# A change to a kernel

A Trainium2 kernel in raw Bass. Each change is traced through the code before it is run; then its result is given, and at the end why.

## The inputs

From the reference program:

~~~python
D_MODEL = 2048
BATCH = 1
SEQ = 256
DEPTH = 2
N_MIXERS = 2
ROPE_THETA = 500000.0
NORM_EPS = 1e-6
BLOCK = 128
POS_OFFSET_MAX = 1024
NEG_INF = -1e30
MLA_HEADS = 16
MLA_Q_RANK = 512
MLA_KV_RANK = 512
MLA_NOPE = 128
MLA_ROPE = 64
MLA_V = 128
MLA_WIDTH = MLA_HEADS * MLA_V
MLA_IN = MLA_Q_RANK + MLA_KV_RANK + MLA_ROPE + MLA_WIDTH
SWA_Q_HEADS = 32
SWA_KV_HEADS = 4
SWA_GROUP = SWA_Q_HEADS // SWA_KV_HEADS
SWA_HEAD_DIM = 64
SWA_WINDOW = 128
SWA_ROPE_DIM = SWA_HEAD_DIM // 4
SWA_WIDTH = SWA_Q_HEADS * SWA_HEAD_DIM
SWA_KV_WIDTH = SWA_KV_HEADS * SWA_HEAD_DIM
SWA_IN = SWA_WIDTH + 2 * SWA_KV_WIDTH + SWA_WIDTH
N_MLA = (DEPTH + 1) // 2
N_SWA = DEPTH // 2
DEPTH_2 = 1
MIX_WIDTH = D_MODEL
ATTN_HEAD_DIM = 128
ATTN_WIDTH = MIX_WIDTH // 2
ATTN_HEADS = ATTN_WIDTH // ATTN_HEAD_DIM
MOBA_BLOCK = 256
MOBA_TOPK = 3
MOBA_QCHUNK = 32
REL_BUCKETS = 32
REL_MAX_DIST = 128
SSM_WIDTH = MIX_WIDTH - ATTN_WIDTH
SSM_HEAD_DIM = 64
SSM_HEADS = SSM_WIDTH // SSM_HEAD_DIM
def setup_inputs(seed=0):
    out = dict(first_inputs(seed))
    for name, value in second_inputs(seed + 1).items():
        if name != "x":
            out[name + "_2"] = value
    return out
def setup_inputs(seed=0):
    import zlib
    import numpy as np
    out = dict(_drawn_inputs(seed))
    spreads = {}
    factors = {'mla_q_norm': 6.856,
     'mla_kv_norm': 4.163,
     'swa_sinks': 2.814,
     'ssm_conv_b_2': 2.707,
     'ssm_norm_w_2': 3.454,
     'ln_mix_post_2': 3.477,
     'ln_ffn_pre_2': 3.283,
     'ffn_conv_b_2': 3.521,
     'ln_ffn_post_2': 4.87}
    for name, (base, spread) in spreads.items():
        noise = np.random.default_rng([zlib.crc32(name.encode()), seed]).standard_normal(out[name].shape)
        drawn = base * np.exp(spread * noise) if base else spread * noise
        out[name] = jnp.asarray(drawn.astype(out[name].dtype))
    for name, factor in factors.items():
        out[name] = (out[name] * factor).astype(out[name].dtype)
    return out
~~~

## The kernel

This version passes the check below. Parts that the changes do not touch are left out, as marked.

~~~python
import math
from contextlib import ExitStack
import numpy as np
import concourse.bass as bass
from concourse import mybir
F32 = mybir.dt.float32
F32R = mybir.dt.float32r
I32 = mybir.dt.int32
ALU = mybir.AluOpType
ACT = mybir.ActivationFunctionType
AX = mybir.AxisListType
P = 128
SEQ = 256
TT = SEQ // P
D = 2048
DC = D // P
EPS = 1e-6
# ... lines 18 to 48 left out
T_OUT = T_MOBA + 16 * 4
T_UP = T_OUT + 32
# ... lines 51 to 53 left out
GROUPS_OUT = (2, 6, 10)
# ... lines 55 to 58 left out
    at = [at for first, at in FIRST_IN if tile >= first][-1]
# ... lines 60 to 67 left out
TURN_BANKS = (tuple(range(8)), (4, 5, 6, 7, 4, 5, 6, 7), (4, 5, 6, 7, 4, 5, 6, 7), (4, 5, 6, 7, 2, 3, 4, 5))
# ... lines 69 to 76 left out
V_LN0, V_LN1, V_QN, V_KVN, V_MIX, V_FFN, V_SSMN, V_XB = 0, 16, 32, 36, 40, 56, 72, 80
V_SLOT0 = 92
def shape_constants():
    c = np.zeros((P, C_ALL), np.float32)
    c[:, C_ID:C_ID + P] = np.eye(P)
    for base, rot in ((C_RMLA, ROPE_D), (C_RSWA, SWA_ROPE)):
        half = rot // 2
# ... lines 84 to 93 left out
    for col, rot in ((0, ROPE_D), (1, SWA_ROPE)):
# ... lines 95 to 120 left out
class Chain:
    def __init__(self, sem, eng):
        self.sem, self.eng, self.base, self.off, self.loop = sem, eng, 0, 0, 0
# ... lines 124 to 128 left out
    def done(self, ins):
        ins.then_inc(self.sem, 1)
        self.off += 1
        at = self.base + self.off
        self.eng.wait_ge(self.sem, at if not self.loop else at + self.i * self.loop)
def program(nc, a, out, toeplitz):
# ... lines 135 to 138 left out
    def sem(name):
        return persistent.enter_context(nc.semaphore(name))
    with ctx:
# ... lines 142 to 145 left out
        nx = sb("nx", [P, TT, D])
        hTh = sb("hT_high", [P, DC, SEQ], F32R)
        hTl = sb("hT_low", [P, DC, SEQ], F32R)
# ... lines 149 to 154 left out
        ss = sb("sum_squares", [P, 4])
        rstd = sb("rstd", [P, 4])
        nhalf = sb("minus_half", [P, 4])
# ... lines 158 to 162 left out
        gbc = sb("gain_rows", [P, D])
        xst = gbc[:, :].rearrange("p (t n) -> p t n", t=TT)
        small = sb("small", [P, 64])
        sq = sb("group_squares", [P, TT, 4])
# ... lines 167 to 249 left out
        ups = sb("up_scaled", [P, 2, 2, SEQ])
# ... lines 251 to 253 left out
        bank = [ctx.enter_context(nc.psum_tensor(f"bank{b}", [P, 512], F32)) for b in range(4)]
# ... lines 255 to 257 left out
        banks = [bank[0][:, :], bank[1][:, :], bank[2][:, :], bank[3][:, :], sc[:, 0, :], sc[:, 1, :],
                 b6[:, :], b7[:, :]]
# ... lines 260 to 275 left out
        row_loads = [(0, V_LN0, a["layer_norm"]), (0, V_QN, a["q_norm"]), (0, V_KVN, a["kv_norm"]),
                     (0, V_MIX, a["ln_mix_pre"]), (0, V_FFN, a["ln_ffn_pre"]), (0, V_SSMN, a["ssm_norm"]),
                     (0, V_XB, a["conv_b"]), (1, 0, a["conv_w"]), (2, 0, a["ffn_b"])]
        row_loads += [(3 + k, 0, a["ffn_w"][88 * k:88 * (k + 1), :]) for k in range(3)]
        N_ROWS = len(row_loads)
        raw_loaded = [sem(f"raw_loaded{s}") for s in range(SLOTS)]
        high_made, low_made, tiles_used = sem("high_made"), sem("low_made"), sem("tiles_used")
        consts_in, ident_in, vec_in, rows_in = sem("consts_in"), sem("ident_in"), sem("vec_in"), sem("rows_in")
        rows_in_act, masks_made = sem("rows_in_act"), sem("masks_made")
        x_in = [sem("x_in0"), sem("x_in1")]
        gain_in, bias_out, bias_in, stored = sem("gain_in"), sem("bias_out"), sem("bias_in"), sem("stored")
# ... lines 287 to 293 stand in the diff
        c_ss, c_rstd, c_scaled = sem("c_ss"), sem("c_rstd"), sem("c_scaled")
        c_tr, c_hh, c_hl = sem("c_tr"), sem("c_hh"), sem("c_hl")
        kr_done = sem("kr_done")
        dve_chain, act_chain, pool_chain = sem("dve_chain"), sem("act_chain"), sem("pool_chain")
        def names(prefix, *what):
            return {w: sem(f"{prefix}_{w}") for w in what}
        pair = ("s_ready", "nb_ready", "exp_done", "p_ready", "pt_ready", "pt0_sb", "pt1_sb", "o_ready",
                "y32_done", "y_split")
# ... lines 302 to 305 left out
        sm = names("ssm", "xr", "conv_in", "conv", "tanh", "xbc", "cb_done", "dt_exp", "dt_ln", "dt_x", "acs", "cols", "rb_cleared", "xs_psum",
                   "xs_out", "cb_psum", "acs_out", "bcast", "seg", "exp", "m_ready", "y_psum", "y_out",
                   "gated", "ss", "rstd", "yn", "y_tr", "y_high", "y_low")
        ff = names("ffn", "ups", "acc", "taps", "gelu", "hidden", "split", "sq", "rs", "scaled", "first_rows", "fin")
        ACT_TAIL = (0, 1, 4, 5, 2, 3, 6, 7)
        DVE_TAIL = (4, 5, 0, 1, 3, 2, 7, 6)
        def start(eng, *groups):
            for st, produced in groups:
                for name in produced.split():
                    eng.sem_inc(st[name], 1)
# ... lines 316 to 319 left out
        def _(sp):
# ... lines 321 to 385 left out
            for b in range(8):
                sp.wait_ge(ff["fin"], b + 1)
# ... lines 388 to 392 left out
        def _(pe):
            start(pe, (ml, "s_ready pt_ready o_ready"), (sw, "s_ready pt_ready o_ready"),
                  (mb, "s_ready pt_ready o_ready"))
            def ready(tile, i=0, n=0):
                pe.wait_ge(low_made, tile + 1 + i * n)
            def block_b(to, w, cols, chunk, act_h, act_l, first, last):
                h, l = cols(whi(*w)), cols(wlo(*w))
                nc.tensor.matmul(to, h, act_h[:, chunk, :], start=first, stop=False, skip_group_check=True)
                nc.tensor.matmul(to, h, act_l[:, chunk, :], start=False, stop=False, skip_group_check=True)
                return nc.tensor.matmul(to, l, act_h[:, chunk, :], start=False, stop=last, skip_group_check=True)
# ... lines 403 to 408 left out
            def span(first, n):
                return lambda w: w[:, first:first + n]
            def tile_b(tile, outs, chunks, per, act_h, act_l, first_chunk, last_chunk, i=0, n=0, offs=None):
                ready(tile, i, n)
                for at, chunk in enumerate(chunks):
                    for b, to in enumerate(outs):
                        last = block_b(to, (tile, i, n), span(at * per + b * P, P), chunk, act_h, act_l,
                                       chunk == first_chunk and b % 2 == 0, chunk == last_chunk)
                last.then_inc(tiles_used, 1)
            def tile_a(tile, outs, chunks, per, act_h, act_l, first_chunk, last_chunk, i=0, n=0, clear=(True, True)):
                ready(tile, i, n)
                for at, chunk in enumerate(chunks):
                    for t, to in enumerate(outs):
                        last = block_a(to, (tile, i, n), span(at * per, per), chunk, t, act_h, act_l,
                                       chunk == first_chunk and clear[t], chunk == last_chunk)
                last.then_inc(tiles_used, 1)
            def f32mm(to, lhsT, rhs, start=True, stop=True):
                return nc.tensor.matmul(to, lhsT, rhs, start=start, stop=stop, skip_group_check=True)
            def flip(to, rows_in_):
                return nc.tensor.transpose(to, rows_in_, ident)
            def transpose_rows():
                for b in range(8):
                    pe.wait_ge(nx_done, b // 2 + 1)
                    wait(pe, nx_done1, b // 2)
                    for c in range(2):
                        for t in range(TT):
                            last = flip(banks[b][:, c * SEQ + t * P:c * SEQ + (t + 1) * P],
# ... lines 436 to 445 stand in the diff
                        for t in range(TT):
                            last = flip(to[:, c * SEQ + t * P:c * SEQ + (t + 1) * P],
                                        src[:, t, (2 * b + c) * P:(2 * b + c + 1) * P])
                    last.then_inc(tr_done, 1)
            def roots_as_row(k, to, ones, diag):
                pe.wait_ge(diag_done, k)
                for t in range(TT):
                    last = f32mm(to[:, t * P:(t + 1) * P], ones, diag[:, t, :])
                last.then_inc(r_psum, 1)
            def out_tile(tile, g, j):
                u = g % 2
                tile_a(tile, [banks[2 * u], banks[2 * u + 1]], (2 * j, 2 * j + 1), 512, yTh, yTl, 0, DC - 1)
            def last_groups(tile, done_before, turned=None):
                for g in range(2, 4):
                    pe.wait_ge(groups_out, done_before + g - 1)
# ... lines 461 to 489 left out
            for g in range(2):
                for j in range(8):
                    if g == 0:
                        pe.wait_ge(hl_done, max(j + 1, 2))
# ... lines 494 to 499 left out
            pe.wait_ge(groups_out, 1)
# ... lines 501 to 514 left out
            def mla_step(i, project, attend):
# ... lines 516 to 533 left out
                if project:
# ... lines 535 to 537 left out
                    for j in range(2):
                        ready(T_MLA + gated_first + j, i, n)
                        for at in range(2):
                            chunk = 2 * j + at
# ... lines 542 to 545 left out
                        last.then_inc(tiles_used, 1)
# ... lines 547 to 550 left out
                    for j in range(2):
                        ready(T_MLA + gated_first + 2 + j, i, n)
                        for at in range(2):
                            chunk = 2 * j + at
# ... lines 555 to 563 left out
                        last.then_inc(tiles_used, 1)
# ... lines 565 to 622 left out
            def swa_scores(i, m):
# ... lines 624 to 626 left out
                for first, q, nk in ((0, 0, P), (P, 1, SEQ)):
                    for h in range(2):
                        half = slice(64 * h, 64 * h + 64)
# ... lines 630 to 729 left out
            def xbc_step(i):
                for u in range(2):
                    pe.wait_ge(sm["xr"], i * 2 + (u + 1))
                    for j in range(4):
                        if isinstance(i, int) and u == 0:
                            if j == 1:
                                turn_mix(3)
                            pe.wait_ge(hl_done, 16 + 2 * j + 2)
# ... lines 738 to 747 left out
            last.then_inc(tiles_used, 1)
# ... lines 749 to 778 left out
            def ssm_columns():
# ... lines 780 to 785 left out
                last.then_inc(sm["cols"], 1)
# ... lines 787 to 865 left out
                    ssm_turned()
                    after(pe, mb["y_split"], 4)
                    tiles(6, 7)
                    for b in range(4):
                        pe.wait_ge(sm["y_low"], b + 1)
                        tiles(8 + 2 * b, 9 + 2 * b)
            moba_step(0, True, False)
            with pe.Fori(1, 4) as i:
# ... lines 874 to 882 stand in the diff
                    for half in range(2):
# ... lines 884 to 901 stand in the diff
            pe.wait_ge(ff["ups"], UP_GROUPS + 1)
            def down_step(i):
                for j in range(8):
                    chunk, half = j % 4, j // 4
                    if j in (0, 2):
                        pe.wait_ge(ff["split"], i * 2 + (j // 2 + 1))
                    if j == 4:
                        pe.wait_ge(ff["ups"], UP_GROUPS + 2)
                    ready(T_DOWN + j, i, 8)
                    for t in range(TT):
                        last = down_rows(i, j, t)
                    last.then_inc(tiles_used, 1)
            def down_rows(i, j, t):
                chunk, half = j % 4, j // 4
                wh, wl = whi(T_DOWN + j, i, 8), wlo(T_DOWN + j, i, 8)
                ah = hidh[:, chunk // 2, chunk % 2, t * P:(t + 1) * P]
                al = hidl[:, chunk // 2, chunk % 2, t * P:(t + 1) * P]
                for k in range(2):
                    to = banks[4 * t + 2 * half + k]
                    first = isinstance(i, int) and i == 0 and chunk == 0
                    w = slice(k * 512, (k + 1) * 512)
# ... lines 923 to 926 left out
            def last_down_step(i):
                for j in range(4):
                    if j in (0, 2):
                        pe.wait_ge(ff["split"], i * 2 + (j // 2 + 1))
# ... lines 931 to 933 left out
                    last.then_inc(tiles_used, 1)
# ... lines 935 to 937 left out
                last.then_inc(ff["first_rows"], 1)
                for j in range(4, 8):
                    down_rows(i, j, 1).then_inc(tiles_used, 1)
# ... lines 941 to 945 left out
        def _(act):
# ... lines 947 to 950 left out
            def split(tile, i=0, n=0):
                tile += LEAD
                s = tile % SLOTS
                act.wait_ge(raw_loaded[s], 16 * (tile // SLOTS + 1) + i * (n // SLOTS * 16))
                if tile >= SLOTS:
                    act.wait_ge(tiles_used, tile - SLOTS + 1 + i * n)
                nc.scalar.copy(whi(tile, i, n), raw[s][:, :]).then_inc(high_made, 1)
            squared = [0]
            def group_squares(g, src, to, sums):
                cols = slice(g * 512, (g + 1) * 512)
                wait(act, sq_done, squared[0])
# ... lines 962 to 965 left out
                last.then_inc(sq_done, 1)
            in_prob = prob[:, :, 0:SEQ], pT[:, :, 0:SEQ]
            def in_hidden_input(t, cols):
                return hTh[:, 8 * t:8 * t + 8, :].rearrange("p c n -> p (c n)")[:, cols]
            def normalise1(count):
                act.wait_ge(rstd_done, count)
                for g in range(1, 4):
                    cols = slice(g * 512, (g + 1) * 512)
                    nc.scalar.activation(nx[:, 1, cols], x[:, 1, cols], ACT.Copy, scale=rstd[:, 1:2]).then_inc(nx_done1, 1)
            def out_projection(tile, order, done_before, first, k, col, with_gain):
                ends = [order.index((0, 7)), order.index((1, 7)), 23, 31]
                for n in range(first - 1, 32 + LEAD):
                    if first <= n < 32:
                        split(tile + n)
                    if n in TURN_AT:
                        chunks_high(k, col, TURN_AT[n])
                    for g in range(4):
                        if n == ends[g] + LEAD:
                            act.wait_ge(groups_out, done_before + g + 1)
                            group_squares(g, x, in_prob, sq)
                            if with_gain:
                                act.wait_ge(gained, g + 1)
                                group_squares(g, nx, in_prob, sq_gained)
            def out_projection_squared(tile, order, first):
                ends = [order.index((0, 7)), order.index((1, 7)), 23, 31]
                for n in range(first - 1, 32):
                    if first <= n:
                        split(tile + n)
                    for g in range(4):
                        if n == ends[g]:
# ... lines 996 to 1005 stand in the diff
                                                    banks[TURN_BANKS[k][b]][:, c * SEQ:(c + 1) * SEQ], ACT.Copy,
                                                    scale=colv[:, 0, col + 2 * b + c:col + 2 * b + c + 1])
                    last.then_inc(hh_done, 1)
            def exponentials(st, p, scale, from_):
                after(act, st["nb_ready"], p + 1)
                if from_ is sc:
                    after(act, st["pt_ready"], p)
                for h in range(2):
                    nc.scalar.activation(prob[:, h, 0:P], from_[:, h, 0:P], ACT.Exp, bias=nb[:, 0, h:h + 1], scale=scale,
                                         accum_out=rs[:, 0, h:h + 1])
                    last = nc.scalar.activation(prob[:, h, P:384], from_[:, h, P:384], ACT.Exp, bias=nb[:, 1, h:h + 1],
                                                scale=scale, accum_out=rs[:, 1, h:h + 1])
# ... lines 1018 to 1022 left out
            def sines(k, co, si):
# ... lines 1024 to 1026 left out
                nc.scalar.activation(co[:, :], turns[:, :], ACT.Sin, scale=-1.0,
# ... lines 1028 to 1034 left out
            last.then_inc(ss_done, 1)
# ... lines 1036 to 1049 left out
            act.wait_ge(groups_out, 1)
# ... lines 1051 to 1054 left out
            act.wait_ge(groups_out, 2)
# ... lines 1056 to 1063 left out
            for b in range(4):
                act.wait_ge(c_tr, b + 1)
                for c in range(2):
                    last = nc.scalar.activation(cTh[:, 2 * b + c, :], c_banks[b][:, c * SEQ:(c + 1) * SEQ], ACT.Copy,
                                                scale=colv[:, 0, V_QN + 2 * b + c:V_QN + 2 * b + c + 1])
                last.then_inc(c_hh, 1)
            def gate_tanh(used, bank=banks[0]):
                act.wait_ge(tiles_used, used)
                nc.scalar.activation(gtan[:, 0:2, :], bank.rearrange("p (h n) -> p h n", h=2), ACT.Tanh,
                                     scale=0.5).then_inc(ml["tanh"], 1)
# ... lines 1074 to 1077 left out
            def mla_step(i, project, attend):
# ... lines 1079 to 1090 left out
                if project:
                    act.wait_ge(tiles_used, T_MLA + gated_first + 2 + i * 8)
# ... lines 1093 to 1103 left out
                if project:
                    act.wait_ge(tiles_used, T_MLA + gated_first + 4 + i * 8)
# ... lines 1106 to 1123 left out
            act.wait_ge(tiles_used, T_KV + 8)
            nc.scalar.copy(kraw[:, :, :], banks[4].rearrange("p (h n) -> p h n", h=2))
            act.wait_ge(rstd_done, 2)
# ... lines 1127 to 1129 left out
            def keys_placed():
                after(act, sw["k_rope"], 1)
                after(act, sw["kz0"], 1)
                for g in range(SWA_KV):
                    for h in range(2):
                        half = slice(64 * h, 64 * h + 64)
                        last = nc.scalar.copy(kz[half, g, h, :], krot[64 * (g % 2):64 * (g % 2) + 64, g // 2, :])
                last.then_inc(sw["kz1"], 1)
            def swa_step(i, project, attend):
# ... lines 1139 to 1151 left out
                if attend:
                    after(act, sw["graw"], i)
                    nc.scalar.activation(gtan[:, :, :], gate[:, :, :], ACT.Tanh, scale=0.5).then_inc(sw["tanh"], 1)
                if project:
# ... lines 1156 to 1165 left out
                    act.wait_ge(tiles_used, T_SWA + 8 + i * 16)
# ... lines 1167 to 1211 left out
            def conv_begin(i, u):
                act.wait_ge(sm["xr"], i * 2 + (u + 2))
                wait(act, sm["xbc"], i * 2 + (u - 1))
                for b in range(2):
                    k = i * 4 + (2 * u + b - 2)
                    last = nc.scalar.activation(conv[:, b, :], xr[:, b, :], ACT.Identity,
                                                scale=column(1, k + 36), bias=column(0, k + V_XB))
# ... lines 1219 to 1231 left out
            nc.scalar.activation(dte[:, :], dte[:, :], ACT.Exp, scale=-1.0).then_inc(sm["dt_exp"], 1)
# ... lines 1233 to 1235 left out
            def moba_step(i, project, attend):
# ... lines 1237 to 1243 left out
                def row_of_residual(j):
                    t, cols = j % 2, slice(j // 2 * 512, (j // 2 + 1) * 512)
                    act.wait_ge(rstd_done, 3)
                    nc.scalar.activation(x[:, t, cols], nx[:, t, cols], ACT.Copy, scale=rstd[:, t:t + 1]).then_inc(residual, 1)
# ... lines 1248 to 1262 left out
                if not project:
# ... lines 1264 to 1269 left out
                    last.then_inc(sm["ss"], 1)
# ... lines 1271 to 1280 left out
                if not project:
                    for b in range(4):
                        act.wait_ge(sm["y_tr"], b + 1)
                        for c in range(2):
                            k = 2 * b + c
                            last = nc.scalar.activation(yTh[:, 8 + k, :], banks[4 + b][:, c * SEQ:(c + 1) * SEQ], ACT.Copy,
                                                        scale=colv[:, 0, V_SSMN + k:V_SSMN + k + 1])
# ... lines 1288 to 1291 left out
                if project:
                    act.wait_ge(tiles_used, T_MOBA + 12 + i * 16)
                    after(act, mb["o_ready"], i)
                    after(act, mb["k_out"], i + 1)
                    for t in range(TT):
                        last = nc.scalar.activation(vm2[:, t, :], banks[2][:, t * SEQ:(t + 1) * SEQ], ACT.Copy,
                                                    scale=r_mix[:, t:t + 1])
# ... lines 1299 to 1302 left out
                if project:
                    act.wait_ge(tiles_used, T_MOBA + 16 + i * 16)
                    after(act, mb["z_out"], i)
                    for t in range(TT):
                        last = nc.scalar.activation(gtan[:, t, :], banks[3][:, t * SEQ:(t + 1) * SEQ], ACT.Tanh,
                                                    scale=r_mix_half[:, t:t + 1])
                    last.then_inc(mb["tanh"], 1)
            moba_step(0, True, False)
            with act.Fori(1, 4) as i:
                moba_step(i, True, True)
# ... lines 1313 to 1325 stand in the diff
                        col = group * 2 + (b + off)
                        last = nc.scalar.activation(to[:, b, :], ups[:, src, b, :], ACT.Identity,
                                                    scale=column(5, col), bias=column(2, col))
                last.then_inc(ff["acc"], 1)
# ... lines 1330 to 1336 stand in the diff
                        wait(act, ff["ups"], group + 3)
                        wait(act, ff["hidden"], group)
                        last_taps(group)
                    if convolve and j == 5:
                        wait(act, ff["taps"], group + 3)
                        nc.scalar.activation(gelu[:, :, :], gacc[:, :, :], ACT.Gelu_apprx_tanh).then_inc(ff["gelu"], 1)
            up_step(0, 0, False)
            up_step(0, 1, True)
# ... lines 1345 to 1348 left out
            for j in range(8):
                split(T_DOWN + j)
                if j == 0:
                    act.wait_ge(ff["ups"], group + 3)
                    act.wait_ge(ff["hidden"], group)
                    last_taps(group)
                if j == 5:
                    act.wait_ge(ff["taps"], group + 3)
                    nc.scalar.activation(gelu[:, :, :], gacc[:, :, :], ACT.Gelu_apprx_tanh).then_inc(ff["gelu"], 1)
# ... lines 1358 to 1362 left out
            for n, b in enumerate(ACT_TAIL):
                if n == 0:
                    act.wait_ge(tiles_used, T_END - 4)
                if n == 4:
                    act.wait_ge(ff["first_rows"], 1)
                if n == 6:
                    act.wait_ge(tiles_used, T_END)
                if n in (2, 5, 7):
                    act.wait_ge(ff["scaled"], n)
                nc.scalar.activation(hTh[:, 2 * b:2 * b + 2, :].rearrange("p c n -> p (c n)"), banks[b], ACT.Square,
                                     accum_out=small[:, b:b + 1]).then_inc(ff["sq"], 1)
        @block.vector
        def _(dve):
# ... lines 1376 to 1381 left out
            def split(tile, i=0, n=0):
                tile += LEAD
                s = tile % SLOTS
                dve.wait_ge(high_made, tile + 1 + i * n)
                v.tensor_tensor(wlo(tile, i, n), raw[s][:, :], whi(tile, i, n).bitcast(F32), ALU.subtract).then_inc(low_made, 1)
            def sum_squares(first, count, sums=sq):
                dve.wait_ge(sq_done, count)
                v.reduce_sum(ss[:, 2 * (first - 1):2 * first], sums[:, :, :], axis=AX.X).then_inc(ss_done, 1)
            def normalise0(count):
                dve.wait_ge(rstd_done, count)
                for g in range(4):
                    cols = slice(g * 512, (g + 1) * 512)
                    for t in reversed(range(TT if g == 0 else 1)):
                        last = v.tensor_scalar(nx[:, t, cols], x[:, t, cols], rstd[:, t:t + 1], None, ALU.mult)
                    last.then_inc(nx_done, 1)
# ... lines 1397 to 1403 stand in the diff
                        last = low_part(hTl[:, f, :], hTh[:, f, :], banks[TURN_BANKS[k][b]][:, c * SEQ:(c + 1) * SEQ],
                                        colv[:, 0, col + f:col + f + 1])
                    last.then_inc(hl_done, 1)
            def roots_on_diagonal(count, to, roots):
                dve.wait_ge(rstd_done, count)
                for t in range(TT):
                    last = v.tensor_scalar(to[:, t, :], ident, roots[:, t:t + 1], None, ALU.mult)
                last.then_inc(diag_done, 1)
# ... lines 1412 to 1415 left out
            def masked_maximum(q, h, added):
                cols = slice(0, P) if q == 0 else slice(P, 384)
                return v.tensor_tensor_reduce(prob[:, h, cols], sc[:, h, cols], added, 1.0, LEAST, ALU.add, ALU.max,
                                              mx[:, q, h:h + 1])
            def row_maxima(st, p, scale, added=None, sink=None):
# ... lines 1421 to 1432 left out
                if sink is None:
                    v.tensor_scalar(nb[:, :, :], mx[:, :, :], -scale, None, ALU.mult).then_inc(st["nb_ready"], 1)
# ... lines 1435 to 1489 left out
            for g in range(2):
# ... lines 1491 to 1494 left out
                dve.wait_ge(tiles_used, T_C + 8 * g + 8)
                for t in range(TT):
                    last = v.tensor_copy(c_sb[:, t, g * RANK:(g + 1) * RANK], banks[2 * g + t])
                last.then_inc(groups_out, 1)
# ... lines 1499 to 1507 left out
            dve.wait_ge(tiles_used, T_KR + 2)
# ... lines 1509 to 1529 left out
            def gate_out(i, bank=banks[0]):
                after(dve, ml["tanh"], i + 1)
                after(dve, ml["y32_done"], i)
                v.scalar_tensor_tensor(gate[:, 0:2, :], gtan[:, 0:2, :], 1.0,
                                       bank.rearrange("p (h n) -> p h n", h=2),
                                       ALU.add, ALU.mult).then_inc(ml["gate"], 1)
# ... lines 1536 to 1538 left out
            def mla_step(i, project, attend):
# ... lines 1540 to 1567 left out
                if project:
                    dve.wait_ge(tiles_used, T_MLA + gated_first + 4 + i * 8)
# ... lines 1570 to 1583 left out
            def out_projection(tile, order, first, k, col, hooks):
                ends = [order.index((0, 7)), order.index((1, 7)), 23, 31]
                for n in range(first - 1, 32):
                    if n >= first:
                        split(tile + n)
                    if n in TURN_AT:
                        chunks_low(k, col, TURN_AT[n])
                    if n in hooks:
                        hooks[n]()
                    if n in ends:
                        g = ends.index(n)
                        dve.wait_ge(tiles_used, tile + n + 1)
                        for t in range(TT):
                            cols = x[:, t, g * 512:(g + 1) * 512]
                            last = v.tensor_tensor(cols, banks[2 * (g % 2) + t], cols, ALU.add)
                        last.then_inc(groups_out, 1)
            def out_projection_gained(tile, order, first):
                ends = [order.index((0, 7)), order.index((1, 7)), 23, 31]
                for n in range(first - 1, 32):
                    if n >= first:
                        split(tile + n)
# ... lines 1605 to 1615 stand in the diff
                v.memset(vz[:, :, :, :], 0.0).then_inc(sw["kz0"], 1)
            out_projection(T_MLAO, ORDER_MLAO, 8, 1, V_LN1, {21: cleared_for_keys})
            for j in range(8):
                split(T_KV + j)
                if j == 1:
                    chunks_low(1, V_LN1, 3)
                if j == 2:
                    sum_squares(1, 4)
                if j == 4:
                    roots_on_diagonal(2, swa_diag, rstd)
# ... lines 1626 to 1629 left out
            def keys_rope():
# ... lines 1631 to 1635 left out
                v.tensor_tensor(krot[:, :, :], krot[:, :, :], k_swapped[:, :, :], ALU.add).then_inc(sw["k_rope"], 1)
            def swa_step(i, project, attend):
# ... lines 1638 to 1655 left out
                def rope(k):
                    if project:
# ... lines 1658 to 1663 left out
                        else:
                            done(v.tensor_tensor(qsr[:, :, :], qsr[:, :, :], over(coss, 4), ALU.mult))
                            v.tensor_tensor(qs_next[:, :, :], qs_next[:, :, :], qsr[:, :, :], ALU.add).then_inc(sw["q_rope"], 1)
                def gates_in():
                    if attend:
                        dve.wait_ge(tiles_used, T_SWA + i * 16)
# ... lines 1670 to 1675 left out
                def gates_out():
                    if attend:
                        after(dve, sw["tanh"], i)
                        v.scalar_tensor_tensor(gate[:, :, :], gtan[:, :, :], 1.0, gate[:, :, :],
                                               ALU.add, ALU.mult).then_inc(sw["gate"], 1)
# ... lines 1681 to 1741 left out
            def with_gain(g):
                cols = slice(g * 512, (g + 1) * 512)
                dve.wait_ge(gain_in, 16)
                dve.wait_ge(groups_out, GROUPS_OUT[1] + g + 1)
# ... lines 1746 to 1753 left out
            dve.sem_inc(sm["conv"], 2)
            dve.sem_inc(sm["xr"], 2)
# ... lines 1756 to 1810 left out
            dve.wait_ge(tiles_used, T_DT + 1)
# ... lines 1812 to 1818 left out
            v.tensor_tensor_scan(acs[:, :], one16[:, :], dte[:, :], 0.0, ALU.mult, ALU.add).then_inc(sm["acs"], 1)
            dve.wait_ge(rel_psum, 1)
            v.tensor_copy(rbv[:, :], banks[3][0:MOBA_H, 0:384]).then_inc(rel_rows, 1)
            def moba_step(i, project, attend):
# ... lines 1823 to 1827 left out
                def token_column(t, u, h, at):
                    col = 2 * i + (8 * u + h + at)
# ... lines 1830 to 1849 left out
                def ssm_out(u):
                    if project:
                        dve.wait_ge(sm["y_psum"], i * 2 + (u + 1))
                        for h in range(2):
# ... lines 1854 to 1856 left out
                            cols = slice(at, at + 64) if isinstance(i, int) else bass.ds(at, 64)
# ... lines 1858 to 1882 left out
                if project:
                    dve.wait_ge(tiles_used, T_MOBA + 4 + i * 16)
# ... lines 1885 to 1891 left out
                if not project:
                    dve.wait_ge(sm["rstd"], 1)
                    for g in range(SSM_G):
                        for t in range(TT):
                            cols = nx[:, t, g * 512:(g + 1) * 512]
# ... lines 1897 to 1917 left out
                if project and not attend:
                    dve.wait_ge(sm["cols"], 1)
# ... lines 1920 to 1931 left out
                if project:
                    dve.wait_ge(tiles_used, T_MOBA + 8 + i * 16)
# ... lines 1934 to 1946 left out
                if project:
                    after(dve, mb["tanh"], i + 1)
                    zs = (nx[:, :, 1024:1280] if isinstance(i, int) else nx[:, :, bass.ds(i * 256 + 1024, 256)])
                    v.scalar_tensor_tensor(zs, gtan[:, 0:2, :], 1.0, banks[3].rearrange("p (h n) -> p h n", h=2),
                                           ALU.add, ALU.mult).then_inc(mb["z_out"], 1)
            moba_step(0, True, False)
            with dve.Fori(1, 4) as i:
                chain.enter(i - 1, 2)
                moba_step(i, True, True)
            chain.leave(3)
            moba_step(4, False, True)
# ... lines 1958 to 1982 stand in the diff
                    last = v.tensor_tensor(ups[:, half, :, :], banks[2 * u + half].rearrange("p (h n) -> p h n", h=2),
                                           over(ffn_r, 2), ALU.mult)
                last.then_inc(ff["ups"], 1)
            def taps(group, b):
                dve.wait_ge(ff["acc"], group + 1)
                for tap in (1, 0):
                    back = 2 - tap
                    for acc, src, off in ((gacc, 0, 0), (uacc, 1, FC)):
                        part = acc[:, b, back:SEQ]
                        last = v.scalar_tensor_tensor(part, ups[:, src, b, 0:SEQ - back],
                                                      column(3 + tap, group * 2 + (b + off)), part, ALU.mult, ALU.add)
                    if tap:
                        done(last)
                if b:
                    last.then_inc(ff["taps"], 1)
            def hidden(group):
                dve.wait_ge(ff["taps"], group + 3)
                dve.wait_ge(ff["gelu"], group + 1)
                at = (hidT[:, 2 * group:2 * group + 2, :] if isinstance(group, int) else hidT[:, bass.ds(group * 2, 2), :])
                v.tensor_tensor(at, gelu[:, :, :], uacc[:, :, :], ALU.mult).then_inc(ff["hidden"], 1)
# ... lines 2003 to 2012 stand in the diff
                            roots_on_diagonal(6, ffn_diag, rstd)
                        if j == 7:
                            roots_in_columns(3 + 1, ffn_r[:, :], banks[6])
                    if convolve and j == 0:
                        scaled_ups(T_UP + 8 * u + i * 16, 1 - u)
                    if convolve and j in (1, 3):
                        taps(group, j // 2)
                    if convolve and j == 5:
# ... lines 2021 to 2028 left out
            for j in range(8):
# ... lines 2030 to 2032 left out
                if j in (1, 3):
                    taps(UP_GROUPS - 1, j // 2)
# ... lines 2035 to 2042 left out
            def output_rows(t, squared):
                dve.wait_ge(ff["sq"], squared)
                v.reduce_sum(ss[:, t:t + 1], small[:, 4 * t:4 * t + 4], axis=AX.X).then_inc(ff["rs"], 1)
                dve.wait_ge(ff["scaled"], squared)
                dve.wait_ge(rstd_done, 7 + t)
                for g in range(4):
                    cols = slice(g * 512, (g + 1) * 512)
                    v.scalar_tensor_tensor(x[:, t, cols], nx[:, t, cols], rstd[:, t:t + 1], x[:, t, cols],
                                           ALU.mult, ALU.add).then_inc(ff["fin"], 1)
            for n, b in enumerate(DVE_TAIL):
                if n == 0:
                    dve.wait_ge(tiles_used, T_END - 4)
                if n == 4:
                    dve.wait_ge(ff["first_rows"], 1)
                if n == 6:
                    output_rows(0, 6)
                    dve.wait_ge(tiles_used, T_END)
                if n in (2, 5, 7):
                    dve.wait_ge(ff["sq"], n)
                t, cols = b // 4, slice(b % 4 * 512, (b % 4 + 1) * 512)
                v.tensor_tensor(nx[:, t, cols], banks[b], gbc[:, cols], ALU.mult).then_inc(ff["scaled"], 1)
            output_rows(1, 8)
        @block.gpsimd
        def _(pool):
            start(pool, (ml, "y_split"), (sw, "y_split vz"), (mb, "y_split"))
            g_ = nc.gpsimd
# ... lines 2069 to 2074 left out
            def reciprocal_roots(n, width, dim, after, count, signal):
                pool.wait_ge(after, count)
                chain.done(g_.tensor_scalar(rstd[:, 0:n], ss[:, 0:n], 1.0 / dim, EPS, ALU.mult, ALU.add))
                g_.tensor_tensor(rstd[:, 0:n], rstd[:, 0:n], nhalf[:, 0:n], ALU.pow).then_inc(signal, 1)
            def split_rows(st, p, n, chunk):
# ... lines 2080 to 2083 left out
                g_.tensor_tensor(l, y32[:, 0:n, :], h.bitcast(F32), ALU.subtract).then_inc(st["y_split"], 1)
# ... lines 2085 to 2089 left out
            g_.tensor_copy(masks[:, 3, :], mdiag).then_inc(masks_made, 1)
# ... lines 2091 to 2098 left out
            def place_values(i):
                cols = slice(0, 64) if isinstance(i, int) else bass.ds(i * 64, 64)
# ... lines 2101 to 2113 left out
            pool.dma_start(gbc[:, :], a["final_norm"].to_broadcast([P, D])).then_inc(gain_in, 16)
            pool.wait_ge(ss_done, 3)
            g_.memset(rb[:, :], NEG).then_inc(sm["rb_cleared"], 1)
            reciprocal_roots(2, 2, D, ss_done, 3, rstd_done)
            pool.wait_ge(ss_done, 4)
            pool.wait_ge(rstd_done, 3)
# ... lines 2120 to 2124 left out
            g_.tensor_scalar(r_mix_half, r_mix, 0.5, None, ALU.mult).then_inc(rstd_done, 1)
# ... lines 2126 to 2142 left out
                if i:
                    split_rows(mb, i - 1, 2, 2 * (i - 1))
                for u in range(2):
                    n = 2 * i + u + 1
                    if n < 8:
                        pool.wait_ge(sm["seg"], n)
                        spread_decays(n)
            reciprocal_roots(4, 2, 512, sm["ss"], 1, sm["rstd"])
# ... lines 2151 to 2157 stand in the diff
                for half in range(2):
                    if free:
                        pool.wait_ge(tiles_used, T_DOWN - 8 + 6 + 2 * half + i * 8)
                    src = (hidT[:, 2 * half:2 * half + 2, :] if isinstance(i, int) else hidT[:, bass.ds(i * 4 + 2 * half, 2), :])
                    g_.tensor_copy(hid32[:, half, :, :], src)
                    chain.done(g_.tensor_copy(hidh[:, half, :, :], src))
                    g_.tensor_tensor(hidl[:, half, :, :], hid32[:, half, :, :], hidh[:, half, :, :].bitcast(F32),
                                     ALU.subtract).then_inc(ff["split"], 1)
            pool.wait_ge(ff["hidden"], 2)
            split_hidden(0, False)
            pool.wait_ge(ff["hidden"], UP_GROUPS)
# ... lines 2169 to 2172 left out
            for t in range(TT):
                one = slice(t, t + 1)
                pool.wait_ge(ff["rs"], t + 1)
                chain.done(g_.tensor_scalar(rstd[:, one], ss[:, one], 1.0 / D, EPS, ALU.mult, ALU.add))
                g_.tensor_tensor(rstd[:, one], rstd[:, one], nhalf[:, one], ALU.pow).then_inc(rstd_done, 1)
# ... lines 2178 to 2205 left out
~~~

## The check

Each version is built for the chip and then run in the instruction-level simulator with its race detector on. The run must end, and the outputs must be finite and agree with the reference within bounds. A version can fail by a data race, a semaphore race, a deadlock, NaN or inf, wrong values, a read of memory that it has not written, or a refusal by the build. The simulator fills memory that was never written with NaN and refuses most reads of bytes that still belong to an earlier tile. The race detector takes semaphore waits and drains, with what follows from them, as order. Queue order serves between TensorE's matmuls and transposes, except in the row-tile case below; on another engine it does not order a compute instruction's write after an earlier compute instruction's read, whatever the distance. It also counts as data races, when nothing orders them, two engines on one PSUM bank and 32-partition quadrant, reads included; two matmuls from different row tiles of one tiling mode into one bank and quadrant; and two Pool instructions in which different Q7 cores both read or both write the same 16 partitions, the cores being counted from each operand's start partition. A wait on an engine's compute instruction covers its earlier compute instructions. Most reads of SBUF or PSUM bytes last written under another tensor's name are refused, padding included.

## Change 1, to the kernel above

~~~diff
--- before.py
+++ after.py
@@ -287,7 +287,7 @@
         mix_in, rel_psum, rel_rows = sem("mix_in"), sem("rel_psum"), sem("rel_rows")
         cols_psum, cols_done, trig_angle, trig_done = sem("cols_psum"), sem("cols_done"), sem("trig_angle"), sem("trig_done")
         ss_done, rstd_done, nx_done, nx_done1 = sem("ss_done"), sem("rstd_done"), sem("nx_done"), sem("nx_done1")
-        sq_done, mix_sq = sem("sq_done"), sem("mix_sq")
+        sq_done, mix_sq, eps_added = sem("sq_done"), sem("mix_sq"), sem("eps_added")
         tr_done, hh_done, hl_done = sem("tr_done"), sem("hh_done"), sem("hl_done")
         x_done, groups_out, gained, residual = sem("x_done"), sem("groups_out"), sem("gained"), sem("residual")
         diag_done, r_psum, r_done = sem("diag_done"), sem("r_psum"), sem("r_done")
@@ -436,10 +436,8 @@
                                         nx[:, t, (2 * b + c) * P:(2 * b + c + 1) * P])
                     last.then_inc(tr_done, 1)
             def turn(k, g, src):
-                if k < 3 and g >= 2:
+                if g >= 2:
                     pe.wait_ge(hl_done, 8 * k + 2 * g - 2)
-                if k == 3 and g == 3:
-                    pe.wait_ge(hl_done, 8 * k + 2)
                 for b in (2 * g, 2 * g + 1):
                     to = banks[TURN_BANKS[k][b]]
                     for c in range(2):
@@ -874,9 +872,29 @@
                 moba_step(i, True, True)
             moba_step(4, False, True)
             last_groups(T_OUT, GROUPS_OUT[2])
-            def turn_ffn(g):
-                pe.wait_ge(x_done, g + 1)
-                turn(3, g, x)
+            def turn_ffn(*bs):
+                for b in bs:
+                    pe.wait_ge(x_done, b + 1)
+                    if b >= 6:
+                        pe.wait_ge(hl_done, 24 + b - 5)
+                    to = banks[TURN_BANKS[3][b]]
+                    for c in range(2):
+                        for t in range(TT):
+                            last = flip(to[:, c * SEQ + t * P:c * SEQ + (t + 1) * P],
+                                        x[:, t, (2 * b + c) * P:(2 * b + c + 1) * P])
+                    last.then_inc(tr_done, 1)
+            def first_up_tile(j):
+                ready(T_UP + j)
+                for half in range(2):
+                    pe.wait_ge(hl_done, 24 + 2 * j + half + 1)
+                    for at in (2 * half, 2 * half + 1):
+                        for b in range(2):
+                            chunk = 4 * j + at
+                            last = block_b(banks[0][:, b * SEQ:(b + 1) * SEQ], (T_UP + j,), span(at * 256 + b * P, P),
+                                           chunk, hTh, hTl, chunk == 0 and b == 0, chunk == DC - 1)
+                    if half == 0 and j < 3:
+                        turn_ffn(*((3,), (4, 5), (6, 7))[j])
+                last.then_inc(tiles_used, 1)
             def up_step(i):
                 for u in range(2):
                     pe.wait_ge(ff["ups"], i * 2 + (u + 1))
@@ -884,18 +902,15 @@
                         to = banks[2 * u + half]
                         for j in range(4):
                             if isinstance(i, int) and u + half == 0:
-                                if j == 1:
-                                    turn_ffn(2)
-                                    turn_ffn(3)
-                                pe.wait_ge(hl_done, 24 + 2 * j + 2)
+                                first_up_tile(j)
+                                continue
                             if isinstance(i, int) and u == 0 and half == 1 and j == 3:
                                 roots_as_row(3, banks[6], ffn_ones[:, :], ffn_diag)
                             tile_b(T_UP + 8 * u + 4 * half + j, [to[:, 0:SEQ], to[:, SEQ:2 * SEQ]],
                                    range(4 * j, 4 * j + 4), 256, hTh, hTl, 0, DC - 1, i, 16)
-            for _ in range(36):
+            for _ in range(22):
                 flip(banks[4][:, 0:P], ident)
-            turn_ffn(0)
-            turn_ffn(1)
+            turn_ffn(0, 1, 2)
             up_step(0)
             with pe.Fori(1, UP_GROUPS // 2) as i:
                 up_step(i)
@@ -996,10 +1011,12 @@
                             act.wait_ge(tiles_used, tile + ends[g] + 1)
                             for t in range(TT):
                                 nc.scalar.activation(in_hidden_input(t, slice(g * 512, (g + 1) * 512)),
-                                                     banks[2 * (g % 2) + t], ACT.Square,
+                                                     banks[2 * (g % 2) + t], ACT.Square, scale=D ** -0.5,
                                                      accum_out=sq[:, t, g:g + 1]).then_inc(mix_sq, 1)
             def chunks_high(k, col, g):
-                for b in (2 * g, 2 * g + 1):
+                banks_high(k, col, 2 * g, 2 * g + 1)
+            def banks_high(k, col, *bs):
+                for b in bs:
                     act.wait_ge(tr_done, 8 * k + b + 1)
                     for c in range(2):
                         last = nc.scalar.activation(hTh[:, 2 * b + c, :],
@@ -1313,13 +1330,13 @@
             moba_step(4, False, True)
             out_projection_squared(T_OUT, ORDER_OUT, 15)
             def x_squares(g):
-                act.wait_ge(x_done, g + 1)
+                act.wait_ge(x_done, 2 * g + 2)
                 group_squares(g, x, (gacc[:, :, :], uacc[:, :, :]), sq)
-            chunks_high(3, V_FFN, 0)
-            chunks_high(3, V_FFN, 1)
+            banks_high(3, V_FFN, 0, 1, 2)
             x_squares(0)
-            chunks_high(3, V_FFN, 2)
-            chunks_high(3, V_FFN, 3)
+            banks_high(3, V_FFN, 3, 4, 5)
+            split(T_UP)
+            banks_high(3, V_FFN, 6, 7)
             def last_taps(group):
                 for b in range(2):
                     for to, src, off in ((gacc, 0, 0), (uacc, 1, FC)):
@@ -1330,7 +1347,8 @@
             def up_step(i, u, convolve):
                 group = i * 2 + (u - 1)
                 for j in range(8):
-                    split(T_UP + 8 * u + j, i, 16)
+                    if convolve or j:
+                        split(T_UP + 8 * u + j, i, 16)
                     if not convolve and j < 3:
                         x_squares(j + 1)
                     if convolve and j == 0:
@@ -1397,7 +1415,9 @@
             def low_part(to, high, psum, gain):
                 return v.scalar_tensor_tensor(to, psum, gain, high.bitcast(F32), ALU.mult, ALU.subtract)
             def chunks_low(k, col, g):
-                for b in (2 * g, 2 * g + 1):
+                banks_low(k, col, 2 * g, 2 * g + 1)
+            def banks_low(k, col, *bs):
+                for b in bs:
                     dve.wait_ge(hh_done, 8 * k + b + 1)
                     for c in range(2):
                         f = 2 * b + c
@@ -1605,11 +1625,14 @@
                     if n in ends:
                         g = ends.index(n)
                         dve.wait_ge(tiles_used, tile + n + 1)
-                        for t in range(TT):
-                            dve.wait_ge(mix_sq, 2 * g + t + 1)
+                        for t in reversed(range(TT)) if g == 3 else range(TT):
+                            if g < 3 or t == 0:
+                                dve.wait_ge(mix_sq, 2 * g + t + 1)
                             last = v.tensor_tensor(nx[:, t, g * 512:(g + 1) * 512], banks[2 * (g % 2) + t],
                                                    gbc[:, g * 512:(g + 1) * 512], ALU.mult)
                         last.then_inc(groups_out, 1)
+                        if g == 0:
+                            v.tensor_scalar(sq[:, :, 0], sq[:, :, 0], EPS, None, ALU.add).then_inc(eps_added, 1)
             def cleared_for_keys():
                 v.memset(swa_ones, 1.0)
                 v.memset(kz[:, :, :, :], 0.0)
@@ -1958,25 +1981,32 @@
             dve.wait_ge(gain_in, 32)
             out_projection_gained(T_OUT, ORDER_OUT, 15)
             dve.wait_ge(mix_sq, 8)
+            dve.wait_ge(eps_added, 1)
             v.reduce_sum(ss[:, 0:2], sq[:, :, :], axis=AX.X).then_inc(ss_done, 1)
-            def new_x(g):
-                dve.wait_ge(rstd_done, 5)
-                dve.wait_ge(groups_out, GROUPS_OUT[2] + 4)
-                dve.wait_ge(residual, 8)
-                cols = slice(g * 512, (g + 1) * 512)
+            dve.sem_inc(ff["taps"], 2)
+            dve.sem_inc(ff["ups"], 2)
+            dve.wait_ge(rstd_done, 5)
+            dve.wait_ge(groups_out, GROUPS_OUT[2] + 4)
+            dve.wait_ge(residual, 8)
+            def new_x(b, n=1):
+                cols = slice(b * 256, (b + n) * 256)
                 for t in range(TT):
                     last = v.scalar_tensor_tensor(x[:, t, cols], nx[:, t, cols], rstd[:, t:t + 1], x[:, t, cols],
                                                   ALU.mult, ALU.add)
-                last.then_inc(x_done, 1)
+                last.then_inc(x_done, n)
             new_x(0)
             new_x(1)
-            chunks_low(3, V_FFN, 0)
             new_x(2)
+            banks_low(3, V_FFN, 0, 1)
             new_x(3)
-            chunks_low(3, V_FFN, 1)
+            banks_low(3, V_FFN, 2)
+            new_x(4, 2)
+            banks_low(3, V_FFN, 3)
+            new_x(6, 2)
+            banks_low(3, V_FFN, 4, 5)
+            split(T_UP)
+            banks_low(3, V_FFN, 6, 7)
             v.memset(ffn_ones[:, :], 1.0)
-            dve.sem_inc(ff["taps"], 2)
-            dve.sem_inc(ff["ups"], 2)
             def scaled_ups(used, u):
                 dve.wait_ge(tiles_used, used)
                 for half in range(2):
@@ -2003,10 +2033,9 @@
             def up_step(i, u, convolve):
                 group = i * 2 + (u - 1)
                 for j in range(8):
-                    split(T_UP + 8 * u + j, i, 16)
+                    if convolve or j:
+                        split(T_UP + 8 * u + j, i, 16)
                     if not convolve:
-                        if j < 2:
-                            chunks_low(3, V_FFN, 2 + j)
                         if j == 4:
                             sum_squares(1, 16)
                         if j == 6:
@@ -2151,7 +2180,8 @@
             split_rows(mb, 3, 2, 6)
             pool.wait_ge(sm["y_out"], 8)
             pool.dma_start(gbc[:, :], a["ln_mix_post"].to_broadcast([P, D])).then_inc(gain_in, 16)
-            reciprocal_roots(2, 2, D, ss_done, 5, rstd_done)
+            pool.wait_ge(ss_done, 5)
+            g_.tensor_tensor(rstd[:, 0:2], ss[:, 0:2], nhalf[:, 0:2], ALU.pow).then_inc(rstd_done, 1)
             reciprocal_roots(2, 2, D, ss_done, 6, rstd_done)
             pool.dma_start(gbc[:, :], a["ln_ffn_post"].to_broadcast([P, D])).then_inc(gain_in, 16)
             def split_hidden(i, free):
~~~

### Trace

1. The diff, hunk by hunk.
 - Semaphore `eps_added` is new.
 - `turn` waits at `g >= 2` for every k.
 - PE: `turn_ffn(*bs)` goes bank by bank. `first_up_tile(j)` is new, mixes turns with matmuls into bank 0. Warm-up flips go from 36 to 22.
 - ACT: the Square of the output projection gets `scale=D ** -0.5`. `banks_high` is new, `x_squares` waits `x_done` at 2g+2, and `split(T_UP)` moves ahead.
 - DVE: `banks_low` is new. `out_projection_gained` runs group 3 in reversed t with fewer `mix_sq` waits and adds EPS to `sq[:, :, 0]`. `new_x` works in 256-column pieces with increments of n, and `split(T_UP)` moves ahead.
 - Pool: the roots for `ss_done` 5 become a single `pow`.

2. Is `turn` still right for k < 3? The `g >= 2` wait is the same line as before for k < 3. The k = 3 case now lives in `turn_ffn`, so nothing is lost there.

3. Bank reuse in `turn_ffn`. `TURN_BANKS[3]` is (4,5,6,7,2,3,4,5). b=6 takes bank 4 and waits `hl_done` 24+1, which is the low part of b=0, itself after `hh_done` 25. b=7 takes bank 5 and waits 26, the low part of b=1. Both readers of each bank are covered. b=4 and b=5 take banks 2 and 3, whose last readers are the Squares and the gained products. DVE passes `mix_sq` 8 and has issued its products before `x_done`, and also waits `groups_out` GROUPS_OUT[2]+4. PE waits `x_done` 5 and 6. Ordered. Bank 0, written by `first_up_tile`, is freed by the same chain.

4. Could the interleaving hang? PE in order: turns 0,1,2 (x_done 1,2,3); tile 0 half 0 needs hl 25; turn 3 needs x_done 4; half 1 needs hl 26; tile 1 half 0 needs hl 27; turns 4,5 need x_done 5,6; half 1 needs hl 28; tile 2 half 0 needs hl 29; turns 6,7 need x_done 8 at most; half 1 needs hl 30; tile 3 needs 31 and 32.
 DVE: x 0,1,2; low 0,1 (hl 26); x 3; low 2 (27); x 4,5; low 3 (28); x 6,7; low 4,5 (30); `split(T_UP)`; low 6,7 (32).
 ACT: high 0,1,2; `x_squares(0)` at `x_done` 2; high 3,4,5; `split(T_UP)`; high 6,7.
 High 3 needs turn 3, which needs hl 25 and `x_done` 4, both before low 3 on DVE. High 4 and 5 need hl 27, given by low 2. The split needs high 3..5 only, and the last half of tile 2 gets hl 30 before the split. No cycle shows. The constants LEAD and SLOTS are left out, but the order of splits per engine is kept: `if convolve or j` skips exactly the tile made early.

5. Increment counts. `new_x` gives 1+1+1+1+2+2 = 8, and `x_squares(3)` waits for 8. The Trainium skill's overview lists compute semaphores as incrementing by 1, while the kernel uses `dve.sem_inc(..., 2)`; whether `then_inc(x_done, 2)` on an engine instruction is refused cannot be read here. It is a small risk.

6. Arithmetic of the mean. Squares are (D^-0.5 · y)², so the sum over four groups is the mean. EPS is added once to group 0's entry per t, then `reduce_sum` and `pow` with `nhalf` follow. This equals the old value. `sq[:, :, 0]` is written by ACT at `mix_sq` 1 and 2; DVE has waited 2 before the add, and ACT's later writes go to columns 1..3. `dve.wait_ge(eps_added, 1)` covers the DVE read-after-write.

7. Moved `sem_inc` of `taps` and `ups`. PE waits `ups` 1 and 2 in the first `up_step`; its data safety comes from `x_done` and `hl_done`, and `ffn_ones` comes before `diag_done` on DVE. This closes.

8. Group 3 of `out_projection_gained`. Both engines gate on the same thing. ACT: `act.wait_ge(tiles_used, tile + ends[g] + 1)`, then t=0 reads bank 2 and t=1 reads bank 3, each incrementing `mix_sq` (to 7, then 8). DVE: `dve.wait_ge(tiles_used, tile + n + 1)` with n=31, then `reversed(range(TT))` gives t=1 first. `if g < 3 or t == 0` is false, so it has no `mix_sq` wait, and `banks[2 * (g % 2) + t]` is bank 3. Then t=0 waits `mix_sq` 7 and reads bank 2.

9. What orders DVE's read of bank 3 with ACT's Square of bank 3? From ACT to DVE: `mix_sq` 8 would do it, but that wait comes only after the loop, as `dve.wait_ge(mix_sq, 8)`; before the read the newest `mix_sq` value seen is 6, from group 2. From DVE to ACT: the hunk shows the whole ACT body of `n == ends[g]`, and it holds only the `tiles_used` wait. ACT never waits `groups_out` between t=0 and t=1. The `split` of n=31 precedes both and waits only `raw_loaded` and `tiles_used`. So the two reads have no order in either direction.

10. Is it a conflict although both only read? `banks[3]` is read over 128 partitions by both engines. The PSUM page of the Trainium skill states that ScalarE read with VectorE read on one bank and quadrant raises the collision, reads included, and the check counts it. The likely timing, DVE on bank 3 while ACT is on bank 2, is not order. The older tail shows the needed form: with `ACT_TAIL` and `DVE_TAIL` crossed, both engines wait at n in (2, 5, 7), ACT on `scaled` and DVE on `sq`. Here only DVE's side waits. Groups 0 to 2 keep the wait and stay clean.

11. Pool's single `pow` writes `rstd[:, 0:2]` after `ss_done` 5, at the same point where the old first step wrote, and signals `rstd_done` once as before. This holds.

12. Weighing. The missing order on bank 3 in group 3 holds on every schedule, and it comes before all the FFN changes. The increment of 2 is only a faint possibility of a refusal. The forecast is a data race report on PSUM bank 3 between ACT's Square and DVE's gained product.

Verdict before the run: it fails with a data race (chance of passing: 6 in 100).

### Result

The version failed with a data race.

~~~text
PsumBankConflict: PSUM bank conflict (core 0): Activation READ(bank3) and the earlier DVE READ(bank3) both use PSUM bank 3, partitions 0-31, and nothing orders them: the earlier instruction is DVE instruction #1234 and engine Activation is only synchronized with DVE instructions through #1230.
Prior Instruction I-11937 : DVE TensorTensor wait:S[tiles_used]>=339 out=[dt.float32@nx_set+3584:[[4096, 128], [1, 512]]] in=[dt.float32@bank3_set:[[512, 128], [1, 512]], dt.float32@gain_rows_set+1536:[[2048, 128], [1, 512]]] op=AluOpType.mult 
Current Instruction I-9661 : ACT Activation out=[dt.float32r@hT_high_set+3584:[[4096, 128], [1, 512]], dt.float32@group_squares_set+7:[[8, 128], [1, 1]]] in=[dt.float32@bank3_set:[[512, 128], [1, 512]], 0, 0.02209708691207961, 0] func=ActivationFunctionType.Square  update:S[mix_sq]++1
~~~

## Trying a fix

Steps 8 to 10 found this. DVE TensorTensor I-11937 is the t=1 product of group 3 (nx+3584, `tiles_used`>=339); ACT Activation I-9661 is the Square whose sum lands at group_squares+7. Activation knows DVE only through #1230, not #1234. The ACT side needs the missing wait on that product.

~~~diff
--- before.py
+++ after.py
@@ -1011,4 +1011,6 @@
                             act.wait_ge(tiles_used, tile + ends[g] + 1)
                             for t in range(TT):
+                                if g == 3 and t == 1:
+                                    act.wait_ge(eps_added, 2)
                                 nc.scalar.activation(in_hidden_input(t, slice(g * 512, (g + 1) * 512)),
                                                      banks[2 * (g % 2) + t], ACT.Square, scale=D ** -0.5,
@@ -1631,4 +1633,6 @@
                             last = v.tensor_tensor(nx[:, t, g * 512:(g + 1) * 512], banks[2 * (g % 2) + t],
                                                    gbc[:, g * 512:(g + 1) * 512], ALU.mult)
+                            if g == 3 and t == 1:
+                                last.then_inc(eps_added, 1)
                         last.then_inc(groups_out, 1)
                         if g == 0:
~~~

`eps_added` reaches 1 at group 0 and 2 at the bank 3 product, so ACT's second Square follows that read, while DVE's bank 2 product still waits for `mix_sq` 7. The crossed order stays and no cycle arises: the bank 3 product needs nothing from either Square of group 3. The second increment follows the first on DVE, so the wait for 1 stays sound. The remaining risk is a fault hidden in the interleaved first up tile, whose LEAD is not printed. Chance of passing: 82 in 100.

The patched version passed the check.

The run confirms that the wait on the bank 3 product closes the conflict and that the interleaved first up tile passes in the simulator; the patched version was not run on a chip. The patch cures the fault. It gives up nothing of the change beyond ACT's freedom to start its last Square before that product ends. `eps_added` now counts two events, the EPS addition and the product, both signalled by DVE in order.

## Why change 1 failed

The deciding rule is in the check and in the PSUM page of the Trainium skill: two engines on one bank and quadrant need order, reads included. The first kernel had it, since DVE waited `mix_sq` 2g+t+1, which is 8 for its last product, before reading bank 3.

A chip can be harmed: the PSUM page measures ScalarE and VectorE reads of one bank as `PSUM_COLLISION` with mostly wrong data when they overlap. Whether these two overlap on a chip is not run.

The trace in hindsight. The forecast was right, and steps 8 to 10 decided it. One sentence of step 4 is false, without bearing on the verdict: "The split needs high 3..5 only". The printed ACT `split` also waits on `raw_loaded` and, where `tile >= SLOTS`, on `tiles_used`, at counts that depend on LEAD and SLOTS, which are left out. Step 6's "ACT's later writes go to columns 1..3" holds only within the output projection: `x_squares(0)` hands `sq` to `group_squares` for group 0 again, but only after `x_done` 2, which follows the EPS addition and the `reduce_sum` on DVE. The patched version keeps that order, the bank-wise turns and the EPS change, so the simulator finds no hang there. It also keeps `last.then_inc(x_done, n)` with n=2, which settles step 5's doubt about the build, though nothing about a chip.

To carry over. When a change reverses one engine's order over PSUM banks that another engine also reads and drops its wait, check that the other engine's access to the bank now read first is ordered after that read, by a new wait or by one already there. Two engines that only read one bank and quadrant need order too.
